# A change to a kernel

A Trainium2 kernel in raw Bass. Each change is traced through the code before it is run; then its result is given, and at the end why.

## The inputs

From the reference program:

~~~python
D_MODEL = 1024
BATCH = 1
SEQ = 512
DEPTH = 1
DEC_BATCH = 8
DEC_SEQ = 1
PAST_LEN = 4096
PAGE_SIZE = 128
F32 = jnp.float32
NORM_EPS = 1e-6
A_HEADS = 6
A_HEAD_DIM = 64
A_WIDTH = A_HEADS * A_HEAD_DIM
DILATED_GROUPS = ((128, 1), (512, 4), (2048, 16))
DIL_KEYS = 128
SWA_SPAN = 2048
B_HEADS = 4
B_HEAD_DIM = 64
B_WIDTH = B_HEADS * B_HEAD_DIM
SB_BLOCK = 128
SB_BIAS_INIT = -6.0
C_HEADS = 4
C_KEY_DIM = 64
C_VAL_DIM = 64
C_KEY_WIDTH = C_HEADS * C_KEY_DIM
C_VAL_WIDTH = C_HEADS * C_VAL_DIM
HGRN_CHUNK = 64
D_GROUPS = 4
D_GROUP_DIM = 64
D_WIDTH = D_GROUPS * D_GROUP_DIM
SGU_CHUNK = 128
N_BRANCH = 4
PROJ_SPLITS = (A_WIDTH, A_WIDTH, A_WIDTH, B_WIDTH, B_WIDTH, B_WIDTH, C_KEY_WIDTH, C_KEY_WIDTH, C_VAL_WIDTH, C_VAL_WIDTH, D_WIDTH, D_WIDTH)
IN_WIDTH = sum(PROJ_SPLITS)
N_EXPERTS = 64
TOP_K = 8
N_EXPERT_GROUPS = 8
TOPK_GROUPS = 4
EXPERT_DIM = 256
SHARED_DIM = 256
ROUTE_SCALE = 2.5
MOE_BLOCK = 128
~~~

The reference program's inputs, by name, type and shape:

~~~text
x_prompt: float32 [1, 512, 1024]
x_sample: float32 [8, 1, 1024]
c_prompt: float32 [1, 1024]
c_sample: float32 [8, 1024]
cache_swa_k: float32 [1, 8, 2048, 6, 64]
cache_swa_v: float32 [1, 8, 2048, 6, 64]
cache_sb_k: float32 [1, 320, 128, 4, 64]
cache_sb_v: float32 [1, 320, 128, 4, 64]
state_hgrn: float32 [1, 8, 4, 64, 64]
page_table: int32 [8, 32]
norm1_g: float32 [1, 1024]
norm2_g: float32 [1, 1024]
w_ada: float32 [1, 1024, 6144]
b_ada: float32 [1, 6144]
w_in: float32 [1, 1024, 3456]
a_q_norm_g: float32 [1, 64]
a_k_norm_g: float32 [1, 64]
sb_bias: float32 [1, 4]
c_lower_bounds: float32 [1, 256]
c_out_norm_g: float32 [1, 64]
sgu_w: float32 [1, 4, 128, 128]
sgu_b: float32 [1, 4, 128]
w_branch_a: float32 [1, 384, 1024]
w_branch_b: float32 [1, 256, 1024]
w_branch_c: float32 [1, 256, 1024]
w_branch_d: float32 [1, 256, 1024]
w_merge_gate: float32 [1, 1024, 4096]
b_merge_gate: float32 [1, 4096]
w_out: float32 [1, 1024, 1024]
w_router: float32 [1, 1024, 64]
b_router: float32 [1, 64]
w_exp_gate: float32 [1, 64, 1024, 256]
w_exp_up: float32 [1, 64, 1024, 256]
w_exp_down: float32 [1, 64, 256, 1024]
w_sh_gate: float32 [1, 1024, 256]
w_sh_up: float32 [1, 1024, 256]
w_sh_down: float32 [1, 256, 1024]
~~~

## The kernel

This version passes the check below. Parts that the changes do not touch are left out, as marked.

~~~python
from contextlib import ExitStack
import concourse.bass as bass
from concourse import mybir
ALU = mybir.AluOpType
ACT = mybir.ActivationFunctionType
F32 = mybir.dt.float32
I32 = mybir.dt.int32
U32 = mybir.dt.uint32
AX = mybir.AxisListType.X
P = 128
D = 1024
KC = D // P
SEQ = 512
NT = SEQ // P
NS = 8
TILES = NT + 1
TOK = SEQ + NS
AH, BH, CH, DG, HD = 6, 4, 4, 4, 64
# ... lines 19 to 37 left out
PANEL = 512
# ... lines 39 to 41 left out
LEVELS = [64, 32, 16, 8, 4, 2, 1]
SEMS = """p_ps p_ready c_prep bs_pe bs_act bs_dve s_act s_soft s_trans const_ready params_in x_in c_in bada_in silu_c     dense_out dense_evac
mod_gain bc_ps rstd_sqrt h_row h_ps hT_evac hro0 hro1
w_in0 w_in1 w_br0 w_br1 w_br2 w_br3 gp0 gp1 fl_ps fl_evac gst0 gst1 modd_out w_late gl_in0 gl_in1 gl_in2 gl_first br_ps qk_sum qk_sqrt qk_norm t_ps t_evac t_act rows_out
# ... lines 46 to 58 left out
        self.eng, self.sem, self.n = eng, sem, 0
# ... lines 60 to 68 left out
IN_ORDER = [2, 0, 1, 3, 4, 5, 6]
KEYS_GATHERED = [11, 11, 10, 0]
ALL_GATHERED = [n + 8 for n in KEYS_GATHERED]
def dense_plan():
    panels = [("in", g, i % 2) for i, g in enumerate(IN_ORDER)]
# ... lines 74 to 79 left out
ROW_ORDER = [NT] + list(range(NT))
# ... lines 81 to 84 left out
for L in range(8):
# ... lines 86 to 90 left out
FILL_AT = {item: f for f, item in enumerate(FILL)}
# ... lines 92 to 95 left out
def trunk(nc, A, O):
    panels = dense_plan()
    at_of = {(kind, g): i for i, (kind, g, _) in enumerate(panels)}
    same_half = [[k for k in range(i) if panels[k][2] == panels[i][2]] for i in range(len(panels))]
    used_at = {"in": lambda g: IN0_OUT + (IN_ORDER.index(g) + 1) * TILES}
# ... lines 101 to 106 left out
    with ExitStack() as ctx:
        sem = {n: ctx.enter_context(nc.semaphore(n)) for n in SEMS}
        total = 53200
        arena = ctx.enter_context(nc.sbuf_tensor("arena", [P, total], F32))
# ... lines 111 to 133 left out
        bank = [ctx.enter_context(nc.psum_tensor(f"bank{i}", [P, 512], F32)) for i in range(8)]
        ident, ones, tri_gt, tri_lt = new([P]), new([P]), new([P]), new([P])
        AM, LM = region(2 * NT * P), region(8 * P)
        amult, aneg = view(AM, [NT, P]), view(AM + NT * P, [NT, P])
        lmask = view(LM, [8, P], dt=I32)
        iota_e, iota_s, iota_b, row_code, pcol = new([NE]), new([LANES * MAXP]), new([MAXB]), new([TILES, TOPK]), new([1])
        d88, sel9, eps_t, sel4 = new([8, 8]), new([P]), new([1]), new([BH])
        qk_g, co_g, sbb = new([2, HD]), new([HD]), new([BH])
        sgu_wt, sgu_bt, w00, b00 = new([DG, P]), new([DG]), new([DG]), new([DG])
        bmg_t, brt = new([32]), new([NE])
        WR = region(KC * NE)
        w_router = view(WR, [KC, NE])
        pt_sb, q4, idx_kv = new([NS], dt=I32), new([1], dt=I32), new([NS, 4], dt=I32)
        cT, gates = new([KC, 9]), new([TILES, TOPK])
        ssq, rstd, qk_ss = new([8]), new([8]), new([TILES, 12])
        nm, den = new([2]), new([2])
        HT = region(KC * TOK)
        hT = view(HT, [KC, TOK])
# ... lines 152 to 154 left out
        X = region(5760)
        W = region(TILES * 1792)
# ... lines 157 to 163 left out
        bs_z = view(BS_Z, [NS, 32, BH])
# ... lines 165 to 169 left out
        panel = [view(ring + 4096 * i, [KC, PANEL]) for i in range(2)]
        panel_wide = [view(ring + 4096 * i, [4, D]) for i in range(2)]
        gate_panel = [view(ring + 2048 * i, [KC, 2 * P]) for i in range(2)]
        late_half = [view(at, [4, PANEL]) for at in (ring + 4096, ring + 6144, RS)]
        LATE_HALVES = [6, 5, 5]
        branch_panel = [view(at, [3, PANEL]) for at in (ring + 4096, ring + 5632, PV, PV + 1536)]
# ... lines 176 to 182 stand in the diff
        bg_rows = view(MOD + 4 * P, [P], 24)
        modT = view(MOD + 5 * P, [2, KC, 9])
        cT32 = view(MOD + 6 * P + 16, [KC, 32])
        bgT = view(MOD + 8 * P + 16, [24])
        hrow = [view(T + 3072 + 1024 * i, [D]) for i in range(2)]
        junk = view(T + 5120, [D])
# ... lines 189 to 196 left out
        l_t, l_s, l_x, l_sh = (view(W + 5632 + 128 * i, [P], dt=I32) for i in range(4))
        l_gt, l_eq, tri_le = view(W + 6144, [P]), view(W + 6272, [P]), view(W + 6400, [P])
# ... lines 199 to 222 left out
        bs_l, bs_lb = (view(X + 1024 * i, [NS, 32, BH]) for i in range(2))
        bs_e = [view(X + 2048 + 1024 * i, [NS, 32, BH]) for i in range(2)]
        bs_tot = view(X + 4096, [NS, BH])
# ... lines 226 to 248 left out
        mT = view(W, [KC, TOK])
# ... lines 250 to 256 left out
        w_shared_gu, w_shared_dn = view(PV + 3072, [KC, PANEL]), view(W + 4160, [2, D])
# ... lines 258 to 263 left out
        xT = [view(HT + 4096 + 1024 * i, [KC, P]) for i in range(3)]
# ... lines 265 to 297 left out
        wgu = [view(at, [2, KC, ED]) for at in lane_gu]
# ... lines 299 to 303 left out
        F_ORDER = ROW_ORDER
# ... lines 305 to 308 left out
        def gate_place(q):
            return gate_panel[q % 2] if q else view(MOD, [KC, 2 * P])
# ... lines 311 to 314 left out
        def cols(t):
            return slice(t * P, t * P + rows(t))
        blk = ctx.enter_context(nc.Block())
        @blk.sync
        def _(sp):
            def load(dst, src, s):
                sp.dma_start(dst, src).then_inc(sem[s], 16)
            def w_panel(name, c0, w):
                return A[name][0, :, c0:c0 + w].rearrange("(c p) n -> p c n", p=P)
            def panel_load(kind, g):
                i = at_of[(kind, g)]
                half = panels[i][2]
                s = f"w_in{half}"
                if same_half[i]:
                    before, g0, _ = panels[same_half[i][-1]]
                    sp.wait_ge(sem["dense_out"], used_at[before](g0))
                dst = panel[half]
                if kind == "in":
                    w = min(PANEL, IN_W - g * PANEL)
                    load(dst[:, :, 0:w], w_panel("w_in", g * PANEL, w), s)
                elif kind == "out":
# ... lines 336 to 339 left out
                    load(dst, w_panel("w_out", g * PANEL, PANEL), s)
            def gate_load(q):
                br, half, c0 = q // 2 % NB, q // 8, q % 2 * 2 * P
                if q == 1:
                    sp.wait_ge(sem["dense_out"], LATE_OUT)
                if q >= 2:
                    sp.wait_ge(sem["fl_ps"], gate_used(q - 2))
                load(gate_place(q), w_panel("w_merge_gate", br * D + half * PANEL + c0, 2 * P), f"gp{q % 2}")
            def late_load(n):
# ... lines 349 to 353 left out
                load(late_half[n % 3], A["w_ada"][0, r0:r0 + 4 * P, g * PANEL:(g + 1) * PANEL].rearrange("(c p) n -> p c n", p=P), f"gl_in{n % 3}")
            def branch_load(k):
# ... lines 356 to 361 left out
                load(branch_panel[k % 4][:, 0:BR_K[br], :], w_panel(name, half * PANEL, PANEL), f"w_br{k % 4}")
            def gate_back(k):
# ... lines 364 to 368 left out
                load(gate_group[k % 3], gated[4 * k:4 * k + 4].rearrange("m p n -> p m n"), f"gl_in{k % 3}" if k else "gl_first")
            def ada_load(n):
                if n == 6:
                    sp.wait_ge(sem["dense_out"], 1)
                src = A["w_ada"][0, n % 2 * 4 * P:(n % 2 + 1) * 4 * P, n // 2 * PANEL:(n // 2 + 1) * PANEL]
                load(ada_half[n], src.rearrange("(c p) n -> p c n", p=P), ADA_SEM[n // 2])
            load(cs[0:NS, :], A["c_sample"], "c_in")
            load(cs[NS:NS + 1, :], A["c_prompt"], "c_in")
            load(xr[:, 0:NT, :], A["x_prompt"][0].rearrange("(t p) d -> p t d", p=P), "x_in")
# ... lines 378 to 386 stand in the diff
            sp.wait_ge(sem["dense_evac"], IN0_OUT + 5 * TILES)
            for n, (name, buf, c) in enumerate((("swa_k", pqk, AW), ("swa_v", pv, 0), ("sb_k", pqk, 2 * AW + BW), ("sb_v", pv, AW))):
                w = AW if n < 2 else BW
                sp.dma_start(O[name + "_p"].rearrange("(t p) n -> p t n", p=P), buf[:, 0:NT, c:c + w]).then_inc(sem["rows_out"], 16)
                sp.dma_start(O[name + "_s"], buf[0:NS, NT, c:c + w]).then_inc(sem["rows_out"], 16)
            gate_load(1)
            def window_load(n):
                cache = A["cache_swa_k"] if n < NS else A["cache_swa_v"]
                src = cache[0, n % NS].rearrange("r h d -> r (h d)")
# ... lines 396 to 402 left out
                for g, step in enumerate((1, 4, 16)):
                    load(dst[:, g, :], src[SWA - P * step:SWA:step, :], f"w_br{n % 4}")
# ... lines 405 to 421 left out
            for two in range(2):
                load(c_S0[two * HD:two * HD + HD, :, :, :], A["state_hgrn"][0].rearrange("b (c two) k v -> two k b c v", two=2)[two], "s0_in")
# ... lines 424 to 432 left out
            for j in range(4):
                load(modd.rearrange("r (g j x) -> j r g x", j=4, x=P)[j], late_raw[32 * j:32 * j + 9, :].rearrange("p (g x) -> p g x", x=P), "modd_out")
            sp.wait_ge(sem["c_new"], 2)
            for two in range(2):
                for c in range(2):
                    load(O["hgrn_s"].rearrange("b (c two) k v -> c two k b v", two=2)[c, two], c_new[two * HD:two * HD + HD, :, c, :], "s0_in")
            sp.wait_ge(sem["c_s"], NT)
            for two in range(2):
                load(O["hgrn_p"].rearrange("(c two) k v -> two k c v", two=2)[two], c_S[two * HD:two * HD + HD, :, :], "hg_out")
# ... lines 442 to 447 left out
            load(mod_sb[0:9, 2, :], modd[:, 0:D], "bada_in")
            for i in range(2):
                sp.wait_ge(sem[f"gst{i}"], 256)
            load(mod_sb[0:9, 0:2, :].rearrange("p a b -> p (a b)"), modd[:, D:3 * D], "bada_in")
            load(gate2, modd[:, 3 * D:4 * D], "bada_in")
# ... lines 453 to 456 left out
            load(bada2.rearrange("p a b -> p (a b)"), A["b_ada"][0, 2 * D:6 * D].partition_broadcast(9), "bada_in")
            load(g9b, A["norm2_g"][0].partition_broadcast(9), "bada_in")
            for k in range(4, 8):
                branch_load(k)
                gate_back(k - 1)
                if k == 5:
                    sp.wait_ge(sem["oT_ps"], 13)
                    load(xr[:, 0:NT, :], A["x_prompt"][0].rearrange("(t p) d -> p t d", p=P), "x2_in")
                    load(xr[0:NS, NT, :], A["x_sample"][:, 0, :], "x2_in")
# ... lines 466 to 469 left out
            sp.wait_ge(sem["mod_gain"], 7)
            load(w_shared_gu[:, :, 0:ED], w_panel("w_sh_gate", 0, ED), "w_late")
            load(w_shared_gu[:, :, ED:2 * ED], w_panel("w_sh_up", 0, ED), "w_late")
            sp.wait_ge(sem["m_acc"], 32)
            load(w_shared_dn, w_panel("w_sh_down", 0, D), "w_late")
            for i, t in enumerate(ROW_ORDER):
                sp.wait_ge(sem["h_row"], TILES + i + 1)
                sp.dma_start(h2d[t * P:t * P + rows(t), :], hrow[i % 2][0:rows(t), :]).then_inc(sem[f"hro{i % 2}"], 16)
                load(x1d[t * P:t * P + rows(t), :], xr[0:rows(t), t, :], "x1_out")
            for t in range(TILES):
                sp.wait_ge(sem["sh_row"], t + 1)
                load(shared[t * P:t * P + rows(t), :], sh[t % 2][0:rows(t), :], f"sh_out{t % 2}")
# ... lines 482 to 484 left out
            load(x1f[:, 0:NT, :], x1d[0:SEQ, :].rearrange("(t p) d -> p t d", p=P), "bada_in")
            load(x1f[0:NS, NT, :], x1d[SEQ:TOK, :], "bada_in")
            load(acc[NT][0:NS, :], shared[SEQ:TOK, :], "bada_in")
            sp.wait_ge(sem["gu_done"], last * 3 + 3)
            for t in range(NT):
                load(acc[t], shared[t * P:t * P + P, :], "bada_in")
            for q in range(3):
                sp.wait_ge(sem[f"yst{q}"], last * 16 + 16)
            for n in range(TILES * TOPK // 2):
# ... lines 494 to 500 left out
                load(fbuf[u % 2][kk][0:rows(t), :, :], yd.rearrange("(n k) d -> n k d", k=TOPK)[t * P:t * P + rows(t), 2 * kk:2 * kk + 2, :], f_sem[u % 2][kk][0])
# ... lines 502 to 508 left out
        def _(pool):
# ... lines 510 to 514 left out
            step(pool.memset(ident, 0.0))
            select(ident, ident, [[-1, P]], 0, 1, ALU.not_equal, 1.0)
            pool.memset(eps_t, EPS)
            pool.memset(cT32, 0.0)
            select(tri_gt, ones, [[-1, P]], 0, 1, ALU.is_gt, 0.0)
            select(tri_lt, ones, [[1, P]], 0, -1, ALU.is_gt, 0.0)
# ... lines 521 to 525 left out
            step(pool.iota(l_t, pattern=[[1, P]], base=0, channel_multiplier=0))
            step(pool.iota(l_s, pattern=[[0, P]], base=0, channel_multiplier=1))
# ... lines 528 to 532 left out
            def param(dst, src):
                pool.dma_start(dst, src).then_inc(sem["params_in"], 16)
# ... lines 535 to 549 left out
            for n in range(64):
                cache = A["cache_sb_k"] if n < 32 else A["cache_sb_v"]
                src = cache[0].rearrange("n (q r) h d -> (n q) (r h d)", q=16)
# ... lines 553 to 557 left out
                elif n == 32:
                    pool.wait_ge(sem["dense_out"], LATE_OUT - TILES)
# ... lines 560 to 568 left out
                pool.indirect_dma_start(out=dst, out_offset=None, in_=src,
# ... lines 570 to 581 left out
            w_rows = [A[name][0].rearrange("e (p c) n -> (e p) (c n)", p=P) for name in ("w_exp_gate", "w_exp_up", "w_exp_down")]
            def weight_rows(dst, src, index, s):
                pool.indirect_dma_start(out=dst, out_offset=None, in_=src, bounds_check=NE * P - 1, oob_is_err=False,
                                        in_offset=bass.IndirectOffsetOnAxis(ap=index, axis=0)).then_inc(sem[s], 16)
# ... lines 586 to 677 left out
        def _(act):
# ... lines 679 to 684 left out
            def hT_copies(i, t, b):
                n = rows(t)
                for j in range(2):
                    act.wait_ge(sem["h_ps"], 2 * i + j + 1)
                    src = bank[b + j][:, 0:4 * n].rearrange("p (c n) -> p c n", n=n)
                    act.copy(hT[:, 4 * j:4 * j + 4, cols(t)], src).then_inc(sem["hT_evac"], 1)
            act.wait_ge(sem["c_in"], 32)
            fn(cs, cs, ACT.Silu).then_inc(sem["silu_c"], 1)
            act.wait_ge(sem["const_ready"], 1)
            act.wait_ge(sem["x_in"], 32)
            for t in range(TILES):
                norm_stats(t, junk)
            for t in range(TILES):
# ... lines 698 to 708 stand in the diff
                      (1920, 2432, pqk, 1280), (2432, 3456, pv, 640)]
# ... lines 710 to 724 stand in the diff
                    act.wait_ge(sem["t_ps"], 4 * t + j + 1)
                    w = 4 if j < 3 else 2
                    src = bank[2 + j][:, 0:P * w].rearrange("p (c n) -> p c n", n=P)
                    act.copy(tt[:, 4 * j:4 * j + w, cols(t)], src).then_inc(sem["t_evac"], 1)
            for i in range(7):
                for u in range(TILES):
# ... lines 731 to 745 left out
            act.copy(tts, bank[2][:, 0:32].rearrange("p (c n) -> p c n", n=NS)).then_inc(sem["t_evac"], 1)
# ... lines 747 to 756 left out
            def evict(f):
                kind, u = FILL[f]
                act.wait_ge(sem["fl_ps"], f + 1)
                if kind == "ada":
                    act.copy(late_raw[:, (u - 4) * P:(u - 3) * P], bank[f % 2][:, 0:P]).then_inc(sem["fl_evac"], 1)
                    return
                if kind == "new":
                    act.copy(c_vb[u], bank[f % 2][:, :].rearrange("p (b v) -> p b v", v=HD)).then_inc(sem["fl_evac"], 1)
                    return
                if kind == "read":
                    for two in range(2):
                        o4 = orow[0:NS, NT, 640:896].rearrange("p (c two v) -> p c two v", two=2, v=HD)[:, :, two, :]
                        last = act.copy(o4, bank[f % 2][32 * two:32 * two + NS, 0:256].rearrange("p (c two v) -> p c two v", two=2, v=HD)[:, :, two, :])
# ... lines 770 to 781 left out
                at = br * KC + half * 4 + m
# ... lines 783 to 796 left out
            for i in range(NI):
# ... lines 798 to 801 left out
                act.copy(a_prT[i % 2][:, 0:w, :], bank[6][:, 0:w * P].rearrange("p (c n) -> p c n", n=P)).then_inc(sem["a_ptc"], 1)
# ... lines 803 to 823 left out
            for h in range(BH):
                if h + 1 < BH:
# ... lines 826 to 834 left out
                act.copy(orow[:, 0:NT, c0:c0 + HD], bank[B_SET[h % 2]][:, 0:NT * HD].rearrange("p (t n) -> p t n", n=HD)).then_inc(sem["b_o"], 1)
# ... lines 836 to 850 left out
            act.copy(as_pT[:, 0:3, :], bank[5][:, 0:144].rearrange("p (g n) -> p g n", n=48))
            act.copy(as_pT[0:NS, 3, :], bank[5][0:NS, 144:192]).then_inc(sem["s_act"], 1)
# ... lines 853 to 860 left out
            for j in range(2):
                act.wait_ge(sem["c_kt"], j + 1)
                act.copy(c_krow[:, 4 * j:4 * j + 4, :], bank[6 + j][:, :].rearrange("p (c n) -> p c n", n=P)).then_inc(sem["c_ktc"], 1)
# ... lines 864 to 870 left out
            for t in range(NT):
# ... lines 872 to 876 left out
                c_root(t, ROW_ORDER[t])
# ... lines 878 to 880 left out
            for t in range(NT):
                for j in range(3):
                    act.wait_ge(sem["oT_ps"], 3 * t + j + 1)
                    w = 4 if j < 2 else 1
                    act.copy(oT[:, 4 * j:4 * j + w, cols(t)], bank[OT_BANK[j]][:, 0:P * w].rearrange("p (c n) -> p c n", n=P)).then_inc(sem["oT_evac"], 1)
            act.wait_ge(sem["oT_ps"], 13)
            act.copy(oT[:, 5:9, SEQ:TOK], bank[7][:, 0:32].rearrange("p (c n) -> p c n", n=NS))
            act.copy(oT[:, 0:5, SEQ:TOK], os_T).then_inc(sem["oT_evac"], 1)
# ... lines 889 to 891 left out
            def spread(k, first, b):
                act.wait_ge(sem["g_ps"], k)
                for c in range(2):
                    last = act.copy(first[:, c * 512:c * 512 + 512], bank[b + c][:, :])
                last.then_inc(sem["mod_b"], 1)
            def row_stats(i):
                act.wait_ge(sem["x1_ready"], 2 * i + 2)
                norm_stats(ROW_ORDER[i], junk2)
            def router_scores(i):
                t = ROW_ORDER[i]
# ... lines 902 to 913 left out
            def sh_result(t):
                n = rows(t)
                act.wait_ge(sem["sh_hT"], t + 1)
                act.copy(shared_midT[t % 2][:, :, 0:n], bank[4][:, 0:2 * n].rearrange("p (c n) -> p c n", n=n)).then_inc(sem["sh_hTc"], 1)
# ... lines 918 to 920 left out
                for m in range(2) if t < NT else ():
                    last = act.copy(sh[t % 2][:, m * 512:(m + 1) * 512], bank[m][:, :])
                for j in range(4) if t == NT else ():
                    last = act.copy(sh[t % 2][0:NS, j * 256:(j + 1) * 256], bank[0][32 * j:32 * j + NS, 0:256])
# ... lines 925 to 930 left out
            for i in range(1, TILES):
# ... lines 932 to 935 left out
                hT_copies(TILES + i, ROW_ORDER[i], 4)
# ... lines 937 to 950 left out
            def rows_half(p, q):
# ... lines 952 to 955 left out
                act.copy(xT[q][:, 0:4, :], bank[0][:, :].rearrange("p (c n) -> p c n", n=P)).then_inc(sem["x_ca"], 1)
            def result_half(p, q):
# ... lines 958 to 961 left out
                act.copy(ybuf[q][:, 0:512], bank[5][:, :]).then_inc(sem["y_a"], 1)
            def middle(p, q):
# ... lines 964 to 967 left out
                act.copy(hmT[q], bank[4][:, 0:2 * P].rearrange("p (c n) -> p c n", n=P)).then_inc(sem["m_hTc"], 1)
# ... lines 969 to 985 left out
            for t in F_ORDER:
                n = rows(t)
                for k in range(TOPK - F_DVE):
                    ins = fn(f_dg[0:n, t, k, 0:n], ident[0:n, 0:n], ACT.Copy, scale=gates[0:n, t, F_DVE + k:F_DVE + k + 1])
                ins.then_inc(sem["f_diag"], 1)
            for u, t in enumerate(F_ORDER):
# ... lines 992 to 995 left out
        def _(dve):
# ... lines 997 to 1000 left out
            dve.tensor_copy(cT32[:, :, 0:9], bank[2][:, 0:72].rearrange("p (c n) -> p c n", n=9)).then_inc(sem["p_ready"], 1)
# ... lines 1002 to 1014 left out
            step(ts_(m_c, m_dist, 0.0, None, ALU.is_ge))
            step(ts_(m_a, m_dist, float(P), None, ALU.is_le))
            for dil in (4, 16):
                step(ts_(m_bits, m_dist, dil - 1, None, ALU.bitwise_and))
                step(ts_(m_b, m_bits, 0.0, None, ALU.is_equal))
# ... lines 1020 to 1037 stand in the diff
                if g >= 2:
                    step(last)
                    last = tt_(out, out, bgT[:, 16 + 4 * (g - 2):20 + 4 * (g - 2)].unsqueeze(2).to_broadcast([P, 4, 9]), ALU.mult)
                step(last)
            def modulated(c):
                return ts_(hT[:, c, 0:SEQ], hT[:, c, 0:SEQ], modT[:, 1, c, NS:NS + 1], modT[:, 0, c, NS:NS + 1], ALU.mult, ALU.add)
            def parameters():
                dve.wait_ge(sem["p_ps"], 3)
                dve.tensor_copy(bmg_t, bank[3][:, 0:32])
                dve.tensor_copy(sgu_bt, bank[3][:, 32:36])
# ... lines 1048 to 1059 stand in the diff
                step(tt_(hT[:, cc, SEQ:TOK], hT[:, cc, SEQ:TOK], modT[:, 1, cc, 0:NS], ALU.mult))
                tt_(hT[:, cc, SEQ:TOK], hT[:, cc, SEQ:TOK], modT[:, 0, cc, 0:NS], ALU.add).then_inc(sem["mod_gain"], 1)
# ... lines 1062 to 1067 stand in the diff
                dve.wait_ge(sem["bada_in"], 32 + 80)
                tt_(mod_sb[0:9, 2, :], mod_sb[0:9, 2, :], bada2[:, 0, :], ALU.add)
                tt_(gate2, gate2, bada2[:, 3, :], ALU.add)
                step(tt_(mod_sb[0:9, 0:2, :], mod_sb[0:9, 0:2, :], bada2[:, 1:3, :], ALU.add))
                gain(g9b)
            def norm_row(i, t):
# ... lines 1074 to 1101 left out
            d8 = ident[0:NS, 0:NS]
            dve.wait_ge(sem["h_ps"], 2 * TILES)
            dve.wait_ge(sem["dense_evac"], IN0_OUT + 1)
            tt_(bs_qd, pqk[0:NS, NT, 768:1024].unsqueeze(1).to_broadcast([NS, NS, BW]), d8.unsqueeze(2).to_broadcast([NS, NS, BW]), ALU.mult).then_inc(sem["bs_dve"], 1)
            for n in range(32):
# ... lines 1107 to 1113 left out
                step(dve.tensor_reduce(bs_z[:, b, 8 * c:8 * c + 8, :], bs_prod.rearrange("p r (h d) -> p r h d", d=HD), AX, ALU.add))
            flat = lambda v: v.rearrange("p b r h -> p (b r) h")
            stt(out=flat(bs_z), in0=flat(bs_z), scalar=SCALE, in1=sbb.unsqueeze(1).to_broadcast([P, NS * 32, BH]), op0=ALU.mult, op1=ALU.add).then_inc(sem["bs_dve"], 1)
            dve.wait_ge(sem["h_ps"], 2 * TILES)
            for t in range(TILES):
# ... lines 1119 to 1121 left out
                dve.wait_ge(sem["dense_evac"], IN0_OUT + 3 * TILES)
# ... lines 1123 to 1125 left out
                dve.tensor_reduce(qk_ss[0:n, t, :], qk_sq[0:n].rearrange("p (h d) -> p h d", d=HD), AX, ALU.add).then_inc(sem["qk_sum"], 1)
# ... lines 1127 to 1144 left out
            for k, s in enumerate((1, 2, 4, 8, 16)):
# ... lines 1146 to 1152 left out
            cross = bank[6][:, 0:32].rearrange("p (b h) -> p b h", h=BH).unsqueeze(2).to_broadcast([P, NS, 32, BH])
# ... lines 1154 to 1157 left out
            def a_front(i):
# ... lines 1159 to 1166 left out
                step(dve.tensor_reduce(nm[:, b:b + 1], a_sm[b][:, 0:w], AX, ALU.max))
# ... lines 1168 to 1193 left out
            def b_front(h):
# ... lines 1195 to 1198 left out
                for j in range(NT):
                    last = tt_(bz[s][:, JO[j]:JO[j] + P], bz[s][:, JO[j]:JO[j] + P], tri_lt, ALU.mult)
                last.then_inc(sem["b_lk"], 1)
            def b_back(h):
# ... lines 1203 to 1208 left out
                for j in range(NT):
                    last = tt_(bl[s][:, JO[j]:JO[j] + P], bl[s][:, JO[j]:JO[j] + P], tri_lt, ALU.mult)
# ... lines 1211 to 1222 left out
            dve.wait_ge(sem["b_o"], BH)
# ... lines 1224 to 1252 left out
            def c_decay(L):
# ... lines 1254 to 1256 left out
                H = LEVELS[L] if L < 7 else P
# ... lines 1258 to 1330 left out
            def c_squares(k, t):
# ... lines 1332 to 1338 left out
                dve.tensor_reduce(c_ss[0:n, t, :], c_sq[0:n], AX, ALU.add).then_inc(sem["c_sum"], 1)
# ... lines 1340 to 1380 left out
            def x1_rows(i):
# ... lines 1382 to 1385 left out
                for c in range(2):
                    cc = slice(c * 512, c * 512 + 512)
                    dve.wait_ge(sem["dense_out"], OUT0_OUT + 2 * i + c + 1)
# ... lines 1389 to 1406 left out
            def top_experts(i):
# ... lines 1408 to 1434 left out
                dve.tensor_reduce(r_M[0:n, t, :], oh.rearrange("p k e -> p e k"), AX, ALU.add).then_inc(sem["r_mask"], 1)
# ... lines 1436 to 1460 left out
            dve.tensor_reduce(r_be, r_mc, AX, ALU.add)
            step(ts_(r_t5, r_jp, pcol, None, ALU.is_le))
            step(ts_(r_mc, r_end, pcol, None, ALU.is_lt))
            dve.tensor_reduce(r_lane, r_t5, AX, ALU.add)
            step(dve.tensor_reduce(r_bp, r_mc, AX, ALU.add))
# ... lines 1466 to 1469 left out
            step(ts_(r_first, r_in, 0.0, None, ALU.is_equal))
# ... lines 1471 to 1474 left out
            ts_(r_cells, iota_s, r_col, r_val, ALU.is_equal, ALU.mult).then_inc(sem["r_tab_in"], 1)
# ... lines 1476 to 1485 left out
            step(dve.tensor_reduce(d_f, r_big, AX, ALU.add))
            step(dve.tensor_copy(d_i, d_f))
            ts_(d_j, d_i, SUB - 1, None, ALU.bitwise_and)
            step(ts_(d_i, d_i, 6, None, ALU.logical_shift_right))
# ... lines 1490 to 1496 left out
            step(ts_(d_i, d_i, 1, None, ALU.logical_shift_right))
# ... lines 1498 to 1501 left out
            for t in range(TILES):
# ... lines 1503 to 1508 left out
                tt_(hs[0:n], iota_s[0:n, 0:P].unsqueeze(1).to_broadcast([n, TOPK, P]), d_part[0:n, t, :].unsqueeze(2).to_broadcast([n, TOPK, P]), ALU.is_equal)
                step(tt_(hb[0:n], iota_b[0:n].unsqueeze(1).to_broadcast([n, TOPK, MAXB]), d_blk[0:n, t, :].unsqueeze(2).to_broadcast([n, TOPK, MAXB]), ALU.is_equal))
# ... lines 1511 to 1513 left out
            ts_(orders[:, 0:MAXB, 0], orders[:, 5:MAXB + 5, 5], 3, None, ALU.logical_shift_right).then_inc(sem["r_ready"], 1)
# ... lines 1515 to 1580 left out
        def _(pe):
            mm, tr = pe.matmul, pe.transpose
            def panel_wait(kind, g):
                i = at_of[(kind, g)]
                pe.wait_ge(sem[f"w_in{panels[i][2]}"], 16 * (len(same_half[i]) + 1))
                return panel[panels[i][2]]
            pe.wait_ge(sem["const_ready"], 1)
            pe.wait_ge(sem["silu_c"], 1)
            for c in range(KC):
                last = tr(bank[2][:, c * 9:(c + 1) * 9], cs[:, c * P:(c + 1) * P], ident[0:9, 0:9])
            last.then_inc(sem["p_ps"], 1)
            pe.wait_ge(sem["bada_in"], 32)
            tr(bank[3][:, 0:24], bg_rows, ident[0:24, 0:24]).then_inc(sem["p_ps"], 1)
            pe.wait_ge(sem["p_ready"], 1)
            def modulation(g):
                pe.wait_ge(sem[ADA_SEM[g]], 32)
                for c in range(KC):
                    for j in range(4):
# ... lines 1599 to 1605 stand in the diff
                    last = mm(bank[b + c][:, :], sel9[0:9, :], mod_sb[0:9, slot, c * 512:c * 512 + 512], start=True, stop=True)
                last.then_inc(sem[s], 1)
            def transposed_row(i, k, t, b):
                n = rows(t)
                pe.wait_ge(sem["h_row"], k + 1)
                for j in range(2):
                    if k:
                        pe.wait_ge(sem["hT_evac"], 2 * (k - 1) + j + 1)
                    for c in range(4):
                        d = (4 * j + c) * P
                        last = tr(bank[b + j][:, c * n:(c + 1) * n], hrow[i % 2][0:n, d:d + P], ident[0:n, 0:n])
                    last.then_inc(sem["h_ps"], 1)
            def projection(i, u):
                t = ROW_ORDER[u]
                w = min(PANEL, IN_W - IN_ORDER[i] * PANEL)
                k = IN0_OUT + i * TILES + u
                src = panel_wait("in", IN_ORDER[i])
# ... lines 1623 to 1655 stand in the diff
                if b >= 2:
                    pe.wait_ge(sem["kvk_used"], 4 * (b - 1))
                mm(bank[4 + b % 2][:, 0:BW], ones[0:NS, :], bs_qd[:, b, :], start=True, stop=True).then_inc(sem["qb_ps"], 1)
            def columns(t):
                pe.wait_ge(sem["qk_norm"], t + 1)
                if t == 0:
                    pe.wait_ge(sem["kvk_used"], 32)
                    pe.wait_ge(sem["dense_evac"], IN0_OUT + 5 * TILES)
                for j in range(4):
                    if t:
                        pe.wait_ge(sem["t_evac"], 4 * (t - 1) + j + 1)
                    for c in range(4 if j < 3 else 2):
                        last = tr(bank[2 + j][:, c * P:(c + 1) * P], pqk[:, t, (4 * j + c) * P:(4 * j + c + 1) * P], ident)
                    last.then_inc(sem["t_ps"], 1)
            spread_at = {2: (0, 1), 7: (2,), 9: (3,), 12: (4,), 14: (5,), 17: (6,), 20: (7,)}
            for k in range(7 * TILES):
                for b in spread_at.get(k, ()):
                    bs_spread(b)
                i, u = k // TILES, k % TILES
# ... lines 1675 to 1681 stand in the diff
            for c in range(4):
                last = tr(bank[2][:, c * NS:(c + 1) * NS], pqk[0:NS, NT, 1280 + c * P:1280 + (c + 1) * P], ident[0:NS, 0:NS])
            last.then_inc(sem["t_ps"], 1)
            def head(h):
                return slice(h % 2 * HD, h % 2 * HD + HD)
            def fill(f):
# ... lines 1688 to 1705 left out
                elif kind == "gate":
                    q, ms = u // 4, slice(u // 2 % 2 * P, u // 2 % 2 * P + P)
                    pe.wait_ge(sem[f"gp{q % 2}"], 16 * (q // 2 + 1))
                    for c in range(KC):
                        last = mm(o[:, 0:HALF], gate_place(q)[:, c, ms], hT[:, c, row_half[u % 2]], start=(c == 0), stop=(c == KC - 1))
                else:
                    for c in range(KC):
# ... lines 1713 to 1715 left out
                        for j in range(4):
                            last = mm(o[32 * j:32 * j + 9, 0:P], cT[:, c, :], late_half[n % 3][:, c % 4, j * P:(j + 1) * P], start=(c == 0), stop=(c == KC - 1))
# ... lines 1718 to 1720 left out
            def a_scores(i):
# ... lines 1722 to 1724 left out
                mm(bank[4 + i % 2][:, 0:(t + 1) * P], tt[head(h), h // 2, cols(t)], tt[head(h), 3 + h // 2, 0:(t + 1) * P],
                   start=True, stop=True).then_inc(sem["a_s"], 1)
            def bs_values(n):
# ... lines 1728 to 1734 left out
                for r in range(8):
                    j = 32 * (r % 4)
                    last = mm(bank[BS_BANK[b // 2]][j:j + BH, b % 2 * BW:b % 2 * BW + BW], bs_w[:, b, 8 * c + r, :], chunk[:, r, :],
# ... lines 1738 to 1740 left out
            for i in range(NI):
# ... lines 1742 to 1749 left out
                for j in range(t + 1):
                    last = tr(bank[6][:, j * P:(j + 1) * P], a_pr[i % 2][:, j * P:(j + 1) * P], ident)
# ... lines 1752 to 1759 left out
            def b_scores(h):
# ... lines 1761 to 1767 left out
                for j in range(NT):
                    b, at = J_BANK[j]
                    last = mm(bank[s + b][:, at:at + JN[j]], tt[head(h), 8 + h // 2, cols(j)], tt[head(h), 6 + h // 2, j * P:SEQ], start=True, stop=True)
                last.then_inc(sem["b_z"], 1)
            b_scores(0)
            for h in range(BH):
                s = B_SET[h % 2]
                if h + 1 < BH:
# ... lines 1776 to 1795 left out
            for b in range(NS):
                for hp in range(2):
                    last = mm(bank[6][:, (2 * b + hp) * BH:(2 * b + hp + 1) * BH], bs_ov[:, b, hp * P:(hp + 1) * P], sel4, start=True, stop=True)
# ... lines 1799 to 1807 left out
            for g in range(3):
                tr(bank[4][0:48, g * P:(g + 1) * P], as_s[:, g, :], ident)
            tr(bank[4][0:48, 384:392], as_self.rearrange("p b h -> p (b h)"), ident[0:NS, 0:NS]).then_inc(sem["s_trans"], 1)
# ... lines 1811 to 1813 left out
            for g in range(3):
                tr(bank[5][:, g * 48:(g + 1) * 48], as_p[:, g * P:(g + 1) * P], ident[0:48, 0:48])
            tr(bank[5][0:NS, 144:192], as_p[:, 384:392], ident[0:48, 0:48]).then_inc(sem["s_trans"], 1)
# ... lines 1817 to 1875 left out
            pe.wait_ge(sem["b_o"], BH)
# ... lines 1877 to 1902 left out
            def out_rows(i):
                t = ROW_ORDER[i]
                for g in range(2):
                    src = panel_wait("out", g)
# ... lines 1907 to 1914 left out
                    last.then_inc(sem["dense_out"], 1)
# ... lines 1916 to 1975 left out
            pe.wait_ge(sem["mod_gain"], 7)
# ... lines 1977 to 2112 left out
~~~

## The check

Each version is built for the chip and then run in the instruction-level simulator with its race detector on. The run must end, and the outputs must be finite and agree with the reference within bounds. A version can fail by a data race, a semaphore race, a deadlock, NaN or inf, wrong values, a read of memory that it has not written, or a refusal by the build. The simulator fills memory that was never written with NaN and refuses most reads of bytes that still belong to an earlier tile.

## Change 1, to the kernel above

~~~diff
--- before.py
+++ after.py
@@ -176,7 +176,9 @@
         vbuf = [ring + 4096, ring + 6144, W + 3072, W + 5120]
         kvbuf = [ring + 4096, ring + 5248, ring + 6400, BS_Z]
         ADA_SEM = ["hg_out", "x1_out", "w_late", "modd_out"]
-        ADA_BANK = [0, 1, 2, 5]
+        ADA_BANK = [5, 3, 2, 5]
+        ADA_ORDER = [0, 2, 1, 3]
+        IN0_BANK = [0, 1, 6, 7, 2]
         ada_at = [PV, PV + 2048, PV + 4096, PV + 6144, W + 6528, RS, PV, PV + 2048]
         ada_half = [view(at, [4, PANEL]) for at in ada_at]
         mod_rows = view(MOD, [4, P])
@@ -378,9 +380,17 @@
             load(xr[0:NS, NT, :], A["x_sample"][:, 0, :], "x_in")
             load(bg_rows[0:16, :], A["b_ada"][0, 0:2 * D].rearrange("(c p) -> c p", p=P), "bada_in")
             load(bg_rows[16:24, :], A["norm1_g"][0].rearrange("(c p) -> c p", p=P), "bada_in")
-            for n in range(8):
+            def first_panel(c, s):
+                src = A["w_in"][0, c * P:(c + 4) * P, IN_ORDER[0] * PANEL:(IN_ORDER[0] + 1) * PANEL]
+                load(panel[0][:, c:c + 4, :], src.rearrange("(c p) n -> p c n", p=P), s)
+            for n in (0, 1, 4, 5):
                 ada_load(n)
-            for g in IN_ORDER:
+            sp.wait_ge(sem["silu_c"], 1)
+            first_panel(0, "c_in")
+            for n in (2, 3, 6, 7):
+                ada_load(n)
+            first_panel(4, "w_in0")
+            for g in IN_ORDER[1:]:
                 panel_load("in", g)
             gate_load(0)
             sp.wait_ge(sem["qk_norm"], TILES)
@@ -698,11 +708,12 @@
                 hT_copies(t, t, 6)
             def spread_chunk(c):
                 fn(hT[:, c, 0:SEQ], hT[:, c, 0:SEQ], ACT.Identity, bias=modT[:, 0, c, NS:NS + 1], scale=modT[:, 1, c, NS:NS + 1]).then_inc(sem["silu_c"], 1)
-            for g in range(4):
-                act.wait_ge(sem["dense_out"], g + 1)
-                act.copy(mod_rows[:, g, :], bank[ADA_BANK[g]][:, 0:P]).then_inc(sem["dense_evac"], 1)
             act.wait_ge(sem["hT_evac"], 2 * TILES)
             for k in range(2):
+                for n in (2 * k, 2 * k + 1):
+                    g = ADA_ORDER[n]
+                    act.wait_ge(sem["dense_out"], n + 1)
+                    act.copy(mod_rows[:, g, :], bank[ADA_BANK[g]][:, 0:P]).then_inc(sem["dense_evac"], 1)
                 act.wait_ge(sem["mod_gain"], 3 * k + 1)
                 spread_chunk(4 * k + 3)
             places = [(0, 768, pqk, 0), (768, 1152, pv, 0), (1152, 1664, pqk, 768), (1664, 1920, pv, 384),
@@ -710,15 +721,16 @@
             def rows_in(i, u):
                 g, t = IN_ORDER[i], ROW_ORDER[u]
                 k = IN0_OUT + i * TILES + u
+                src = bank[k % 2 if i else IN0_BANK[u]]
                 act.wait_ge(sem["dense_out"], k + 1)
                 for lo, hi, buf, at in places:
                     a, b = max(lo, g * PANEL), min(hi, (g + 1) * PANEL)
                     if a < b and t < NT:
                         last = act.copy(buf[:, t, at + a - lo:at + b - lo],
-                                        bank[k % 2][:, a - g * PANEL:b - g * PANEL])
+                                        src[:, a - g * PANEL:b - g * PANEL])
                     for c in range(a, b, P) if t == NT else ():
                         j = (c - g * PANEL) // P
-                        last = act.copy(buf[0:NS, NT, at + c - lo:at + c - lo + P], bank[k % 2][32 * j:32 * j + NS, 0:P])
+                        last = act.copy(buf[0:NS, NT, at + c - lo:at + c - lo + P], src[32 * j:32 * j + NS, 0:P])
                 last.then_inc(sem["dense_evac"], 1)
             def columns(t):
                 for j in range(4):
@@ -1020,18 +1032,9 @@
                 step(tt_(m_a, m_a, m_b, ALU.add))
             step(tt_(amult, m_a, m_c, ALU.mult))
             step(ts_(aneg, amult, 0.0, -BIG, ALU.is_equal, ALU.mult))
-            step(tt_(l_x, l_t, l_s, ALU.bitwise_xor))
-            step(tt_(l_gt, l_t, l_s, ALU.is_gt))
-            for L, H in enumerate(LEVELS):
-                step(ts_(l_sh, l_x, H.bit_length() - 1, None, ALU.logical_shift_right))
-                step(ts_(l_eq, l_sh, 1.0, None, ALU.is_equal))
-                step(tt_(lmask[:, L, :], l_eq, l_gt, ALU.mult))
-            step(ts_(lmask[:, 7, :], l_x, 0.0, None, ALU.is_equal))
-            step(tt_(tri_le, tri_lt, ident, ALU.add))
-            step(dve.tensor_reduce(sel4, ident.rearrange("p (j m) -> p m j", j=4)[:, 0:BH, :], AX, ALU.add))
             def modulation(g):
                 cc = slice(g % 2 * 4, g % 2 * 4 + 4)
-                dve.wait_ge(sem["bc_ps"], g + 1)
+                dve.wait_ge(sem["bc_ps"], ADA_ORDER.index(g) + 1)
                 src = bank[ADA_BANK[g]][:, P:2 * P].rearrange("p (c n) -> p c n", n=32)[:, :, 0:9]
                 out = modT[:, g // 2, cc, :]
                 last = tt_(out, src, bgT[:, 4 * g:4 * g + 4].unsqueeze(2).to_broadcast([P, 4, 9]), ALU.add)
@@ -1048,12 +1051,19 @@
                 for g in range(DG):
                     last = tt_(sgu_wt[:, g, :], bank[4][:, g * P:(g + 1) * P], tri_le, ALU.mult)
                 last.then_inc(sem["p_ready"], 1)
-            modulation(0)
-            modulation(1)
+            def mask_levels():
+                step(tt_(l_x, l_t, l_s, ALU.bitwise_xor))
+                step(tt_(l_gt, l_t, l_s, ALU.is_gt))
+                for L, H in enumerate(LEVELS):
+                    step(ts_(l_sh, l_x, H.bit_length() - 1, None, ALU.logical_shift_right))
+                    step(ts_(l_eq, l_sh, 1.0, None, ALU.is_equal))
+                    step(tt_(lmask[:, L, :], l_eq, l_gt, ALU.mult))
+                step(ts_(lmask[:, 7, :], l_x, 0.0, None, ALU.is_equal))
+                step(tt_(tri_le, tri_lt, ident, ALU.add))
+                step(dve.tensor_reduce(sel4, ident.rearrange("p (j m) -> p m j", j=4)[:, 0:BH, :], AX, ALU.add))
             for k in range(2):
                 cc = slice(4 * k, 4 * k + 4)
-                if k:
-                    parameters()
+                modulation(k)
                 modulation(2 + k)
                 dve.sem_inc(sem["mod_gain"], 1)
                 dve.wait_ge(sem["hT_evac"], 2 * TILES)
@@ -1062,6 +1072,9 @@
                 for c in range(4 * k, 4 * k + 3):
                     last = modulated(c)
                 last.then_inc(sem["mod_gain"], 1)
+                if k == 0:
+                    parameters()
+                    mask_levels()
             def gain(g):
                 stt(out=mod_sb[0:9, 1, :], in0=mod_sb[0:9, 1, :], scalar=1.0, in1=g, op0=ALU.add, op1=ALU.mult).then_inc(sem["mod_gain"], 1)
             def late_modulation():
@@ -1599,7 +1612,7 @@
                         last = mm(bank[ADA_BANK[g]][32 * j:32 * j + 32, 0:P], cT32[:, c, :], ada_half[2 * g + c // 4][:, c % 4, j * P:(j + 1) * P], start=(c == 0), stop=(c == KC - 1))
                 last.then_inc(sem["dense_out"], 1)
             def modulation_columns(g):
-                pe.wait_ge(sem["dense_evac"], g + 1)
+                pe.wait_ge(sem["dense_evac"], ADA_ORDER.index(g) + 1)
                 tr(bank[ADA_BANK[g]][:, P:2 * P], mod_rows[:, g, :], ident).then_inc(sem["bc_ps"], 1)
             def broadcasts(slot, b, s):
                 for c in range(2):
@@ -1623,33 +1636,49 @@
                 if k - IN0_OUT >= 2:
                     pe.wait_ge(sem["dense_evac"], k - 1)
                 for c in range(KC):
-                    if i == 0 and u == 0 and c % 4 == 0:
-                        pe.wait_ge(sem["mod_gain"], 2 + 3 * (c // 4))
-                    if i == 0 and u == 1 and c % 4 == 0:
-                        pe.wait_ge(sem["silu_c"], 2 + c // 4)
-                        pe.wait_ge(sem["mod_gain"], 3 + 3 * (c // 4))
                     if t < NT:
                         last = mm(bank[k % 2][:, 0:w], hT[:, c, cols(t)], src[:, c, 0:w], start=(c == 0), stop=(c == KC - 1))
                     for j in range(w // P) if t == NT else ():
                         last = mm(bank[k % 2][32 * j:32 * j + NS, 0:P], hT[:, c, cols(t)], src[:, c, j * P:(j + 1) * P], start=(c == 0), stop=(c == KC - 1))
                 last.then_inc(sem["dense_out"], 1)
+            def first_projection(u, k):
+                t = ROW_ORDER[u]
+                out = bank[IN0_BANK[u]]
+                for c in range(4 * k, 4 * k + 4):
+                    if t < NT:
+                        last = mm(out[:, :], hT[:, c, cols(t)], panel[0][:, c, :], start=(c == 0), stop=(c == KC - 1))
+                    for j in range(4) if t == NT else ():
+                        last = mm(out[32 * j:32 * j + NS, 0:P], hT[:, c, cols(t)], panel[0][:, c, j * P:(j + 1) * P], start=(c == 0), stop=(c == KC - 1))
+                if k:
+                    last.then_inc(sem["dense_out"], 1)
             for t in range(3):
                 transposed_row(t, t, t, 6)
             modulation(0)
             for t in range(3, TILES):
                 transposed_row(t, t, t, 6)
-            modulation(1)
-            modulation(2)
-            for g in range(3):
-                modulation_columns(g)
+            modulation_columns(0)
             pe.wait_ge(sem["params_in"], 16 * NPARAM)
             tr(bank[3][:, 0:32], bmg_r, ident[0:32, 0:32])
             tr(bank[3][:, 32:36], sgub_r, ident[0:4, 0:4])
             for g in range(DG):
                 last = tr(bank[4][:, g * P:(g + 1) * P], sguw_r[:, g, :], ident)
             last.then_inc(sem["p_ps"], 1)
+            modulation(2)
+            modulation_columns(2)
+            pe.wait_ge(sem["c_in"], 32 + 16)
+            pe.wait_ge(sem["mod_gain"], 2)
+            first_projection(0, 0)
+            pe.wait_ge(sem["mod_gain"], 3)
+            pe.wait_ge(sem["silu_c"], 2)
+            for u in range(1, 4):
+                first_projection(u, 0)
+            pe.wait_ge(sem["p_ready"], 2)
+            modulation(1)
+            first_projection(4, 0)
+            modulation_columns(1)
             modulation(3)
             modulation_columns(3)
+            panel_wait("in", IN_ORDER[0])
             def bs_spread(b):
                 if b == 0:
                     pe.wait_ge(sem["bs_dve"], 1)
@@ -1675,7 +1704,15 @@
                 if i == 6 and u == NT:
                     pe.wait_ge(sem["bs_dve"], 3)
                     mm(bank[6][:, 0:32], tri_gt, bs_tot.rearrange("p b h -> p (b h)"), start=True, stop=True).then_inc(sem["bs_pe"], 1)
-                projection(i, u)
+                if k == 0:
+                    pe.wait_ge(sem["mod_gain"], 5)
+                if k == 1:
+                    pe.wait_ge(sem["mod_gain"], 6)
+                    pe.wait_ge(sem["silu_c"], 3)
+                if i:
+                    projection(i, u)
+                else:
+                    first_projection(u, 1)
                 if i == 6 and u >= 1:
                     columns(u - 1)
             pe.wait_ge(sem["t_evac"], 13)
~~~

### Trace

1. The hunks, in order.
 - Places: `ADA_BANK` goes from [0,1,2,5] to [5,3,2,5]. `ADA_ORDER` = [0,2,1,3] and `IN0_BANK` = [0,1,6,7,2] are new.
 - SP: the ada loads are reordered. The first panel is loaded as two halves, on `c_in` and `w_in0`.
 - ACT: the `mod_rows` copies are split into pairs (0,2) and (1,3).
 - ACT `rows_in`: the source bank for i = 0 comes from `IN0_BANK`.
 - DVE: the block that makes `l_x`, `l_gt`, `lmask`, `tri_le` and `sel4` is removed, and the `bc_ps` count goes by `ADA_ORDER`.
 - DVE: that block becomes `mask_levels()`. `modulation(k)` moves into the loop.
 - DVE: `parameters()` then `mask_levels()` run at the end of trip k = 0.
 - PE: the `dense_evac` count goes by `ADA_ORDER`.
 - PE: `first_projection` is new and the prologue is reordered.
 - PE: i = 0 in the main loop runs the second half of the contraction.

2. SP loads. Could `c_in` be met by the wrong increments? ACT waits `c_in` 32 and only then does Silu, which raises `silu_c` to 1. SP waits `silu_c` 1 before `first_panel(0, "c_in")`, so the third 16 comes after that wait has been met. PE waits `32 + 16`, the full count. `first_panel(4, "w_in0")` gives 16, and `panel_wait("in", 2)` asks 16*(0+1) = 16. Later panels in half 0 count the first panel as one earlier load, as before. This closes.

3. The ada buffers. Halves 6 and 7 reuse PV and PV+2048, which hold halves 0 and 1. `ada_load(6)` waits `dense_out` 1, and the first `dense_out` increment is `modulation(0)`, the reader of halves 0 and 1. `modulation(0)` needs `hg_out` 32, from loads issued before that wait. There is no cycle, and the overwrite is ordered.

4. Modulation counts. The PE order is 0, 2, 1, 3, giving `dense_out` 1, 2, 3, 4. ACT waits n+1 for g = 0, 2, 1, 3. `modulation_columns` waits 1, 2, 3, 4 through `ADA_ORDER.index(g) + 1`, and DVE's `bc_ps` waits are 1, 2 in trip 0 and 3, 4 in trip 1. All agree.

5. Could PE, ACT and DVE wait in a circle?
 - ACT copies g = 0 and 2, then waits `mod_gain` 1. DVE gives that after `modulation(0)` and `modulation(2)`, fed by the first two column transposes.
 - PE waits `mod_gain` 2 and 3 and `silu_c` 2, all produced in trip 0.
 - PE then waits `p_ready` 2 from `parameters()`, which needs `p_ps` 3. PE raised `p_ps` before `modulation(2)`.
 - Trip 1 needs PE's `modulation(1)` and `modulation(3)`, which come next. No cycle appears.

6. Banks.
 - Bank 5 serves g = 0 and g = 3. `modulation(3)` comes after PE's wait for `mod_gain` 3, hence after DVE read g = 0.
 - Bank 3 holds the parameter transposes, then g = 1. PE waits `p_ready` 2, raised by the last instruction of `parameters()`, after both bank 3 copies in the DVE queue.
 - Bank 2 holds g = 2, then u = 4. ACT's copy is covered by `dense_evac` 2, and DVE's read comes before `mod_gain` 2.
 - Banks 6 and 7 held transposed rows. DVE waits `hT_evac` 10 before the gains that PE waits for.

7. The split accumulation groups. Each u has its own bank. Its c = 0 matmul has `start=True`, and c = 4..7 resume later. The Trainium skill's PSUM page says a second `first_mm` in the same bank and quadrant destroys an open group. Do banks 0, 1, 6, 7 or 2 get another start between the halves? `modulation(1)` uses bank 3, the g = 1 transpose uses bank 3, and g = 3 uses bank 5. None touches an open group. The sample tile's four outputs are in separate quadrants of bank 0.

8. The second half. At k = 0 PE waits `mod_gain` 5, the sample columns of chunks 4..7. At k = 1 it waits `mod_gain` 6 and `silu_c` 3, the prompt columns. `panel_wait` covers panel chunks 4..7. In trip i = 1, `projection` has k = 9 with `IN0_OUT` = 4, which is bank 1. It waits `dense_evac` 8, past u = 1's eviction at 6. Closed.

9. The moved mask block: who reads its outputs, and when? The old DVE order was the block with `step(tt_(tri_le, tri_lt, ident, ALU.add))`, then `modulation(0)`, `modulation(1)`, trip k = 0, and only in trip k = 1 `parameters()`. The new order in trip k = 0 is:
 `parameters()`
 `mask_levels()`
 The body of `parameters()` contains `last = tt_(sgu_wt[:, g, :], bank[4][:, g * P:(g + 1) * P], tri_le, ALU.mult)` for g = 0..3, so `tri_le` is read there. Its only printed writer is now inside `mask_levels()`, one call later. Python calls emit in that order and the DVE queue is strict FIFO, so every schedule reads before the write.

10. Could the bytes of `tri_le` already be right or finite? `tri_le` is `view(W + 6400, [P])`, arena words W+6400 to W+6527. The neighbours are `l_gt` at W+6144, `l_eq` at W+6272 and `ada_half[4]` from W+6528, and none reaches it. Pool writes `l_t` and `l_s` at W+5632 and W+5760, `tri_gt` and `tri_lt`, not `tri_le`. The projection rows that later land in W come from `rows_in`, which needs `dense_out` 5, after `mod_gain` 5, after `parameters()`. No printed earlier writer exists. Some Pool lines are left out, but the block being moved holds the computation of this triangle.

11. The effect. The arena words are still the simulator's NaN fill. Bank 4 times NaN is NaN, so all four groups of `sgu_wt` become NaN. `mask_levels()` then writes the right triangle too late; nothing printed recomputes `sgu_wt`. The gating branch would carry NaN onwards.

12. The remaining moved readers. `lmask` and `sel4` serve later code; the printed `sel4` read is in the matmul that reads `bs_ov`, well after. Could `rows_in` overwrite the mask scratch while DVE uses it? The first eviction needs `mod_gain` 5, an engine-attached increment issued after `mask_levels()`. Closed.

13. Weighing. Semaphore counts, banks, split groups and panel halves close on the printed lines. One fault remains and is certain on every schedule: `parameters()` multiplies by `tri_le` before `mask_levels()` writes it. The cause is a read before the write. As the unwritten arena is filled with NaN, and the read stays inside the one arena tensor, it should show as NaN in `sgu_wt` on the way. A report naming the unwritten read itself is the near alternative.

Verdict before the run: it produces NaN or inf (chance of passing: 4 in 100).

### Result

The version read memory that it had not written, or went out of bounds.

~~~text
RuntimeError: Attempt to read data for sbuf tensor arena (id: 6) accessed memory that's uninitialized
~~~

## Trying a fix

Step 9 found it: the uninitialized words of `arena` are `tri_le`, W+6400 to W+6527, read by `parameters()` before `mask_levels()` writes them. Swapping the two calls supplies the triangle and keeps the block out of the path before trip 0.

~~~diff
--- before.py
+++ after.py
@@ -1074,6 +1074,6 @@
                 last.then_inc(sem["mod_gain"], 1)
                 if k == 0:
+                    mask_levels()
                     parameters()
-                    mask_levels()
             def gain(g):
                 stt(out=mod_sb[0:9, 1, :], in0=mod_sb[0:9, 1, :], scalar=1.0, in1=g, op0=ALU.add, op1=ALU.mult).then_inc(sem["mod_gain"], 1)
~~~

The write of `tri_le` goes through `step` before `parameters()` reads it. `mask_levels()` waits on no PE result, so `p_ready` 2 only comes later and no circle forms. The first `rows_in` write still follows `mod_gain` 5, after both calls. The semaphore totals on the printed lines stay the same. What remains is a second fault hidden by the early stop, perhaps in a split group or a left-out line. Chance of passing: 85 in 100.

The patched version passed the check.

The run confirms that writing `tri_le` before `parameters()` cures the fault; the patched version was not run on a chip. All of `mask_levels()` now stands ahead of the multiply that raises `p_ready` 2, so its overlap with PE's `modulation(1)`, which change 1 allowed, is given up. Moving only the `tri_le` step to just before the `parameters()` call should keep that overlap.

## Why change 1 failed

The rule comes from the check and the code: each operand byte that a VectorE multiply reads needs a write before its first read. Before the change the mask block stood ahead of both trips, and so ahead of `parameters()`. A chip would be harmed too: by the Trainium skill's PSUM page the VectorE queue is strict FIFO, so the multiplies would take whatever SBUF holds there, and nothing printed recomputes `sgu_wt`.

The trace in hindsight. Step 9 decided the case, but the predicted form of failure was wrong. Step 13 is false where it says "it should show as NaN in `sgu_wt` on the way": the simulator refused the read, though it stays inside the one arena tensor. Step 11's "all four groups of `sgu_wt` become NaN" is false in this run for the same reason.

Step 8's `IN0_OUT` = 4 and step 10's absence of an earlier Pool writer rested on left-out lines. The refused read, gone once the two calls are swapped, bears out the second. The passing run of the patched version also bears out that the counts, banks and split groups of steps 2 to 8 hold in the simulator.

To carry over. When a block of table-building instructions is moved into a helper that is called later, list each tensor it writes and compare the new call position with the first reader of each, on the same engine too. A view into one large arena is still checked for unwritten bytes when VectorE reads it, so expect a refused read there rather than NaN downstream.
